# Recurrent, convolution, attention and FFN layers of a hybrid model step

A Trainium2 kernel in Tile, and a series of changes to it. Each change is traced through the code, then its result is given.

The kernel runs 1024 prompt columns and eight sample columns (T = 1032) through a gated linear recurrence, memory attention, a convolution module and FFNs, with D = 1024 held as eight tiles of 128 partitions. Each operand of the main matmuls is split into a high F32R part written mostly by ScalarE and a low part written by VectorE, and three passes accumulate their products in PSUM, usually over three blocks of 344 columns. The FFN builds each pair of blocks from seven products listed in `QP`, and `conv(i)` and `evac` run between products as a staged pipeline. Most SBUF tiles share the tag `s` with 38 slots, and a tile returns its slot after its last reader. The code holds no explicit semaphores: every read is ordered after the writes that stand before it in the code.

## The inputs

The reference program's inputs, by name, type and shape:

~~~text
x_prompt: float32 [1, 1024, 1024]
x_sample: float32 [8, 1, 1024]
state_lru_h: float32 [1, 8, 1024]
state_lru_conv: float32 [1, 8, 3, 1024]
state_cmod_conv: float32 [1, 8, 30, 1024]
state_ffn_conv: float32 [2, 8, 2, 3072]
cache_mem_k: float32 [2, 8, 256, 4, 256]
cache_mem_v: float32 [2, 8, 256, 4, 256]
mem_prompt: float32 [1, 256, 1024]
norm_mix: float32 [2, 1024]
norm_xa: float32 [2, 1024]
norm_ffn: float32 [2, 1024]
norm_final: float32 [1024]
lru_w_in: float32 [1, 1024, 2048]
lru_conv_w: float32 [1, 4, 1024]
lru_conv_b: float32 [1, 1024]
lru_wa: float32 [1, 4, 256, 256]
lru_ba: float32 [1, 1024]
lru_wx: float32 [1, 4, 256, 256]
lru_bx: float32 [1, 1024]
lru_lambda: float32 [1, 1024]
lru_w_out: float32 [1, 1024, 1024]
cm_w_pw1: float32 [1, 1024, 2048]
cm_b_pw1: float32 [1, 2048]
cm_dw_w: float32 [1, 31, 1024]
cm_dw_b: float32 [1, 1024]
cm_ln_g: float32 [1, 1024]
cm_ln_b: float32 [1, 1024]
cm_w_pw2: float32 [1, 1024, 1024]
mem_norm: float32 [2, 1024]
xa_w_q: float32 [2, 1024, 1024]
xa_w_kv: float32 [2, 1024, 2048]
xa_w_o: float32 [2, 1024, 1024]
ffn_w_up: float32 [2, 1024, 6144]
ffn_conv_w: float32 [2, 3, 3072]
ffn_conv_b: float32 [2, 3072]
ffn_w_down: float32 [2, 3072, 1024]
~~~

## The kernel

This version passes the check below. Parts that the changes do not touch are left out, as marked.

~~~python
from contextlib import ExitStack
import concourse.bass as bass
import concourse.tile as tile
from concourse import mybir
from concourse.masks import make_identity
from concourse._compat import with_exitstack
F32 = mybir.dt.float32
F32R = mybir.dt.float32r
AF = mybir.ActivationFunctionType
ALU = mybir.AluOpType
AX = mybir.AxisListType
PSUM = bass.MemoryType.PSUM
P = 128
D = 1024
KD = 8
NP = 1024
NS = 8
T = NP + NS
CH = 344
NCH = 3
NMEM = 256
NH = 4
HD = 256
EPS = 1e-6
ISQ = HD ** -0.5
PASSES = ((0, 0), (0, 1), (1, 0))
GS = 4
NVT = 4
JS = tuple(range(8))
JP = (4, 5, 6, 7)
DW = (6, 3)
SKEW = 1
GH = (2, 4, 5, 6)
PK = (5, 4)
TAIL = 8
GO = ((1, 3, 5, 7), (1, 3, 5, 7), (1, 4, 7))
POP = ((0,) * 8, (0, 1, 1, 2, 2, 2, 2, 2), (0, 1, 1, 2, 2, 0, 0, 0))
CM = 0
PQ = 3
WK = (0, 4, 5)
LAST = (0, 392, 776, 1032)
NSLOT = 38
NRAW = 3
NPART = 3
LOOK = 2
RAHEAD = 1
@with_exitstack
def hybrid_step(
    ctx: ExitStack,
# ... lines 50 to 52 left out
    w_kv, w_in, w_gate, w_lout, w_q, w_o, w_up, w_down, w_pw1, w_pw2,
    y_cols, o_lru_h_p, o_lru_conv_p, o_cm_p, o_ffn_p, o_mem_k, o_mem_v,
    o_lru_h_s, o_lru_conv_s, o_cm_s, o_ffn_s,
):
    nc = tc.nc
    ctx.enter_context(tc.manual_schedule())
    V, S, G, PE = nc.vector, nc.scalar, nc.gpsimd, nc.tensor
    cp = ctx.enter_context(tc.tile_pool(name="cp", bufs=1))
    sp = ctx.enter_context(tc.tile_pool(name="sp", bufs=NSLOT))
    wp = ctx.enter_context(tc.tile_pool(name="wp", bufs=1))
    pa = ctx.enter_context(tc.tile_pool(name="pa", bufs=2, space=PSUM))
    dp = ctx.enter_context(tc.tile_pool(name="dp", bufs=1, space=bass.MemoryType.DRAM))
# ... lines 65 to 68 left out
    def const(shape, name):
        return cp.tile(shape, F32, tag=name, name=name)
    def dram(shape, name):
        return dp.tile(shape, F32, tag=name, name=name)
    def slot(name, shape=None, dt=F32):
        return sp.tile(shape or [P, T], dt, tag="s", name=nm(name))
    def small(name, shape, big=False):
        return sp.tile(shape, F32, tag="mb" if big else "m", name=nm(name), bufs=3 if big else 10)
    banks = {}
    def use_banks(kind):
        if banks:
            banks["pool"].release()
        banks["pool"] = tc.alloc_tile_pool(name=nm(kind), bufs=2 if kind == "mm" else 3, space=PSUM, reuse_waits="tile")
    use_banks("mm")
    def mmt():
        return banks["pool"].tile([P, NCH, 512], F32, tag="mm", name=nm("mm"))
    def qmt():
        return banks["pool"].tile([P, 2, 512], F32, tag="qm", name=nm("qm"))
    def aux():
        return pa.tile([P, 512], F32, tag="aux", name=nm("aux"))
    def v3(t):
        return t.rearrange("p (c t) -> p c t", c=NCH)
    def act(out, in_, func=AF.Copy, **kw):
        return S.activation(out=out, in_=in_, func=func, **kw)
    def tt(e, out, a, b, op):
        return e.tensor_tensor(out=out, in0=a, in1=b, op=op)
    def stt(out, a, sc, b, op0=ALU.mult, op1=ALU.add, **kw):
        return V.scalar_tensor_tensor(out=out, in0=a, scalar=sc, in1=b, op0=op0, op1=op1, **kw)
    def bc(ap, axis, shape):
        return ap.unsqueeze(axis).to_broadcast(shape)
    def f32(ap):
        return ap.bitcast(F32)
# ... lines 101 to 113 left out
    def part_tiles(name, shape=None):
        return (slot(name + "h", shape, F32R), slot(name + "l", shape, F32R))
# ... lines 116 to 123 left out
    def parts_of(name, src, e=None):
        h, l = part_tiles(name, list(src.shape))
        act(h, src)
        tt(e or V, l, src, f32(h), ALU.subtract)
        return (h, l)
    order = []
    def w_cols(key, src, nk=KD, n=P):
        order.append((key, [P, nk, n], src))
# ... lines 132 to 135 left out
    LRU_ORDER = ["r0", "r1", "r2", "r3", "g0", "r4", "r5", "g1", "r6", "r7", "g2", "b0", "b1", "b2",
# ... lines 137 to 169 left out
    class W:
        def __init__(self, shape):
            self.n = shape[1] // 2
            half = [shape[0], self.n, *shape[2:]]
            self.h = [wp.tile(half, F32R, tag="wh", name=nm("wh"), bufs=2 * NPART) for _ in range(2)]
            self.l = [wp.tile(half, F32R, tag="wl", name=nm("wl"), bufs=2 * NPART) for _ in range(2)]
        def __getitem__(self, part):
            t = (self.h, self.l)[part]
            return lambda k: t[k // self.n][:, k % self.n]
    def load_raw(n):
        while wstate["raw"] < min(n, len(order)):
            key, shape, src = order[wstate["raw"]]
            t = wp.tile(shape, F32, tag="w", name=nm("w"), bufs=NRAW)
# ... lines 183 to 203 left out
    def getw(key, look=LOOK):
        i = wstate["cur"]
        assert order[i][0] == key, (order[i][0], key)
        prep(1 + look)
        wstate["cur"] += 1
        return wmade[i]
# ... lines 210 to 212 left out
    def pump(n=None):
        for _ in range(len(bg) if n is None else min(n, len(bg))):
            bg.pop(0)()
    def mms(ps, w, xs, ks, chunks, hooks=None, first=0, last=None, passes=(0, 1, 2)):
        last = len(xs) - 1 if last is None else last
        for k in ks:
# ... lines 219 to 224 left out
            for f in (hooks or {}).get(k, ()):
                f()
    def step(ps, w, xs, hooks=None):
        mms(ps, w, xs, range(len(xs)), range(NCH), hooks)
    def table(name, src, rows):
# ... lines 230 to 238 left out
    def ca(key, m, i=0, n=1):
        return colA[:, m, offA[key] + i:offA[key] + i + n]
    def cb_(key, m, i=0, n=1):
        return colB[:, m, offB[key] + i:offB[key] + i + n]
# ... lines 243 to 276 left out
    def kv_start(l, mem):
# ... lines 278 to 289 left out
        return kv
    def kv_cols(kv, cc, hooks=()):
        ps = mmt()
        if cc % 2 == 0:
            kv.t[cc // 2] = [slot("kvtok", [P, D]) for _ in range(2)]
        for kp in range(4):
            w = getw(("kv", kv.l, cc, kp))
            for k in (2 * kp, 2 * kp + 1):
                for t in range(2):
                    for n, (wi, xi) in enumerate(PASSES):
                        PE.matmul(ps[:, t, :], kv.memg[k // 4][xi][:, k % 4, t * P:(t + 1) * P], w[wi](k % 2),
                                  start=(k == 0 and n == 0), stop=(k == KD - 1 and n == len(PASSES) - 1))
            if kp < len(hooks):
                hooks[kp]()
        dst = kv.t[cc // 2]
        for t in range(2):
            act(dst[t][:, (cc % 2) * 512:(cc % 2 + 1) * 512], ps[:, t, :], scale=mrs[:, t:t + 1])
        if cc % 2 == 1:
            o = (o_mem_k if cc < 2 else o_mem_v)[kv.l, 0].rearrange("m h d -> m (h d)")
            for t in range(2):
                G.dma_start(out=o[t * P:(t + 1) * P, :], in_=dst[t])
                if cc == 3:
                    G.dma_start(out=kvd[kv.l][:, :, 512 + t * 256:512 + (t + 1) * 256].rearrange("h p c -> p h c"),
                                in_=dst[t].rearrange("p (h c) -> p h c", h=NH))
    def kv_kt(kv):
        kts = {}
        def unit(hf, m):
            if m == 0:
                kts[hf] = slot("KT", [P, 4, NMEM])
            a = aux()
            for d in range(2):
                for t in range(2):
                    c0 = (hf * 4 + m + d) * P
                    PE.transpose(a[:, d * 256 + t * P:d * 256 + (t + 1) * P], kv.t[0][t][:, c0:c0 + P], ident)
            V.tensor_copy(kts[hf][:, m:m + 2, :], a.rearrange("p (d t) -> p d t", d=2))
            if m == 2:
                G.dma_start(out=kvd[kv.l][2 * hf:2 * hf + 2, :, 0:512].rearrange("h p c -> p h c"),
                            in_=kts[hf].rearrange("p (h d) m -> p h (d m)", h=2))
        return [lambda hf=hf, m=m: unit(hf, m) for hf in range(2) for m in (0, 2)]
    def kv_head(l, h):
        raw = slot("kvraw", [P, D])
        nc.sync.dma_start(out=raw, in_=kvd[l][h])
        return raw
    kv0 = kv_start(0, mem)
    def norm_tile(st, m, xm, g, late=False):
        parts = None if g is None else part_tiles("xg")
        if parts:
            act(parts[0], xm, scale=g)
        if m == 0:
            st["acc"] = slot("acc")
            act(st["acc"], xm, AF.Square)
        else:
            q = slot("sq")
            act(q, xm, AF.Square)
            if late:
                st["late"] = st.get("late", []) + [q]
            else:
                tt(V, st["acc"], st["acc"], q, ALU.add)
        if parts:
            stt(parts[1], xm, g, f32(parts[0]), ALU.mult, ALU.subtract)
        return parts
    class Rms:
        def __init__(self, *accs, n=T):
            self.accs = accs
            self.n = n // 4
            self.a = self.t = None
        def add(self, acc, first, last):
            if first:
                self.a = aux()
            for g in range(4):
                PE.matmul(self.a[32 * g:32 * g + 32, 0:self.n], ones_mean[:, 0:32], acc[:, g * self.n:(g + 1) * self.n],
                          start=first, stop=last, tile_position=(0, 32 * g))
        def root(self):
            q = self.q = slot("rq", [P, self.n])
            act(q, self.a[:, 0:self.n], AF.Sqrt, bias=eps_t)
            V.reciprocal(out=q, in_=q)
        def stats(self):
            for i, acc in enumerate(self.accs):
                self.add(acc, i == 0, i == len(self.accs) - 1)
            self.root()
        def row(self, out, g):
            PE.matmul(out, ident[:, 32 * g:32 * g + 1].to_broadcast([P, P]), self.q, start=True, stop=True)
        def spread(self, *gs):
            if self.t is None:
                self.t = slot("rstd")
            for g in gs:
                a = aux()
                self.row(a[:, 0:self.n], g)
                act(self.t[:, g * self.n:(g + 1) * self.n], a[:, 0:self.n])
        def part(self, c):
            if c == 0:
                self.stats()
            else:
                self.spread(2 * c - 2, 2 * c - 1)
    def lead(st, todo, hooks={}):
        r = Rms(st["acc"])
        held = None
        for i, ((key, xs), fin) in enumerate(todo):
            ps = mmt()
            w = getw(key)
            hk = {k: list(v) for k, v in hooks.get(i, {}).items()}
            if i == 1:
                for c in range(NCH):
                    hk.setdefault(WK[c], []).insert(0, lambda c=c: r.part(c))
            step(ps, w, xs, hk)
            if i == 0:
                held = (ps, fin)
                continue
            if i == 1:
                held[1](held[0], r.t)
            fin(ps, r.t)
            pump(2 if i < len(todo) - 1 else 0)
        return r.t
    xd = [x_cols] + [dram([KD, P, T], f"xd{i}") for i in range(1, 5)]
    def spill(i, m, xm):
        S.dma_start(out=xd[i][m], in_=xm)
    def reload(i, m):
        t = slot("x")
        nc.sync.dma_start(out=t, in_=xd[i][m])
        return t
    HT = T // 2
    HC = HT // 2
    def qprod(acc, w, x, first, last):
        n = 2 * len(x[0])
        for k in range(n):
            for i, (wi, xi) in enumerate(PASSES):
                for c in range(2):
                    PE.matmul(
                        acc[:, c, 0:HC], w[wi][:, k, :], x[xi][k // 2][:, k % 2, c * HC:(c + 1) * HC],
                        start=first and k == 0 and i == 0, stop=last and k == n - 1 and i == len(PASSES) - 1,
                        skip_group_check=True)
    def hv(t):
        return t.rearrange("p (c t) -> p c t", c=2)
    class Quarters:
        def __init__(self):
            self.y = {}
            self.t = {}
            self.ops = {n: ([None, None], [None, None]) for n in ("b11", "t1", "t2", "b21", "t3", "b22", "t4")}
        def tile(self, m, xm, g):
            for hf in range(2):
                if m % 2 == 0:
# ... lines 431 to 443 left out
        def high(self, n, i):
            h = self.ops[n][0]
            h[i] = slot(n + "h", [P, 2, HT], F32R)
            act(h[i], self.src(n, i))
        def low(self, n, i):
            h, l = self.ops[n]
            l[i] = slot(n + "l", [P, 2, HT], F32R)
            tt(V, l[i], self.src(n, i), f32(h[i]), ALU.subtract)
# ... lines 452 to 454 left out
    QP = {"P1": ("a", "b11", True, False), "P6": ("b", "t2", True, False), "P2": ("a", "b21", False, True),
          "P7": ("b", "t3", False, False), "P5": ("c", "t1", True, False), "P4": ("b", "t4", False, True),
          "P3": ("c", "b22", False, True)}
    QFIRST = ((0, "P1"), (0, "P5"), (1, "P1"), (0, "P2"), (1, "P2"), (0, "P6"), (1, "P6"), (0, "P7"), (1, "P7"),
              (0, "P4"), (0, "P3"), (1, "P4"), (1, "P5"), (2, "P1"), (1, "P3"))
    QLAST = ("P5", "P1", "P6", "P2", "P7", "P4", "P3")
# ... lines 461 to 463 left out
    class QWeights:
        SUM = {"P5": 1, "P6": 2, "P7": 3, "P3": 4}
        def __init__(self, pairs, seq):
            self.pairs, self.seq = pairs, seq
            self.sums, self.made, self.slots = {}, {}, {}
# ... lines 469 to 474 left out
        def fetch(self):
            while self.left.get(self.done) == 0:
                self.done += 1
            load_raw(min(self.done + NRAW, self.base + 2 * len(self.pairs)))
# ... lines 479 to 507 left out
        def high(self, n):
            if n < len(self.seq):
                w = self.made[n] = (wp.tile([P, 4, P], F32R, tag="wh", name=nm("wh"), bufs=2 * NPART),
                                    wp.tile([P, 4, P], F32R, tag="wl", name=nm("wl"), bufs=2 * NPART))
                act(w[0], self.src(n))
        def low(self, n):
            if n < len(self.seq):
                w = self.made[n]
                tt(V, w[1], self.src(n), f32(w[0]), ALU.subtract)
# ... lines 517 to 524 left out
    def x_tile(m):
        xg.append(norm_tile(st, m, xt[m], ca("mix", m, 0)))
# ... lines 527 to 543 left out
    tt(V, sc_[:, 4, :], sc_[:, 1, :], sc_[:, 4, :], ALU.subtract)
    V.reciprocal(out=sc_[:, 5, :], in_=sc_[:, 2, :])
    tt(V, sc_[:, 4, :], sc_[:, 4, :], sc_[:, 5, :], ALU.mult)
    tt(V, sc_[:, 3, :], sc_[:, 3, :], sc_[:, 4, :], ALU.add)
    V.tensor_scalar(out=sc_[:, 5, :], in0=lam, scalar1=-1.0, scalar2=0.0, op0=ALU.mult, op1=ALU.max)
    tt(V, sc_[:, 3, :], sc_[:, 3, :], sc_[:, 5, :], ALU.add)
    V.tensor_scalar(out=c8[:, 0, :], in0=sc_[:, 3, :], scalar1=8.0, scalar2=None, op0=ALU.mult)
# ... lines 551 to 556 left out
    lstash = const([P, KD, 20], "lstash")
    xl, sgm, yl = {}, {}, {}
    def conv_taps(out, src, taps, n):
        for s_, w in taps:
            stt(out[:, s_:n], src[:, 0:n - s_], w, out[:, s_:n])
    late = []
    def flush():
        while late:
            late.pop(0)()
    def rec_fin(j):
        def fin(ps, rstd, mid=None):
            r = slot("rec")
            tt(V, v3(r), ps[:, :, 0:CH], v3(rstd), ALU.mult)
            if mid:
                mid()
            V.tensor_copy(lstash[:, j, 0:11], r[:, NP - 3:T])
            c = slot("cv")
            V.tensor_scalar(out=c, in0=r, scalar1=ca("cw", j, 3), scalar2=ca("cb", j), op0=ALU.mult, op1=ALU.add)
            conv_taps(c, r, [(1, ca("cw", j, 2)), (2, ca("cw", j, 1)), (3, ca("cw", j, 0))], NP)
            tt(V, c[:, NP:T], c[:, NP:T], lru_s[:, j, :], ALU.add)
            yl[j] = c
            late.append(lambda: xl.update({j: parts_of("xl", c)}))
        return fin
    def gate_hooks(b):
        w = getw(("gates", b), look=0)
        hk = {}
        for n in range(4):
            i, d = n // 2, n % 2
            def unit(i=i, d=d):
                j = 2 * b + d
                ps = mmt()
                step(ps, [lambda k, n=n: w[n](i)[:, k, d * P:(d + 1) * P] for n in range(2)], [xl[2 * b], xl[2 * b + 1]])
                s = slot("sg")
                act(v3(s), ps[:, :, 0:CH], AF.Sigmoid, bias=ca("ba" if i == 0 else "bx", j))
                sgm[(i, j)] = s
            hk[GH[n]] = [unit]
        return hk
    def lru_chain(b):
        js = (2 * b, 2 * b + 1)
        a, a2 = {}, {}
        def one():
            for j in js:
                a[j] = slot("a")
                th = sgm[(0, j)]
                act(a[j], th, AF.Exp, scale=c8[:, 1, j:j + 1])
                act(th, th, AF.Tanh, scale=c8[:, 0, j:j + 1])
                a2[j] = slot("a2")
                act(a2[j], a[j], AF.Square)
        def two():
            for j in js:
                th = sgm[(0, j)]
                stt(th, a2[j], 1.0, th, ALU.add, ALU.mult)
            for j in js:
                act(sgm[(0, j)], sgm[(0, j)], AF.Sqrt)
        def three():
            for j in js:
                u = sgm[(1, j)]
                tt(V, u, u, yl[j], ALU.mult)
                tt(V, u, u, sgm[(0, j)], ALU.mult)
            for j in js:
                u, y = sgm[(1, j)], yl[j]
                V.tensor_tensor_scan(out=y[:, 0:NP], data0=a[j][:, 0:NP], data1=u[:, 0:NP], initial=0.0,
                                     op0=ALU.mult, op1=ALU.add)
                tt(V, y[:, NP:T], a[j][:, NP:T], ca("sth", j, 0, NS), ALU.mult)
                tt(V, y[:, NP:T], y[:, NP:T], u[:, NP:T], ALU.add)
                V.tensor_copy(lstash[:, j, 11:20], y[:, NP - 1:T])
        return [one, two, three]
    op = {}
    def gate_fin(j):
        def fin(ps, rstd, mid=None):
            g = slot("gate")
            tt(V, v3(g), ps[:, :, 0:CH], v3(rstd), ALU.mult)
            if mid:
                mid()
            act(g, g, AF.Gelu_apprx_tanh)
            def rest():
                tt(V, g, g, yl[j], ALU.mult)
                op[j] = parts_of("op", g)
            late.append(rest)
        return fin
    wstate["skew"] = 1
    rstd = lead(st, [(("r0", xg), rec_fin(0)), (("r1", xg), rec_fin(1))])
    o = [n for n in LRU_ORDER[2:]]
    pieces = []
    while o:
        n = o.pop(0)
        w = getw(n)
        hk, blk = None, None
        if o and o[0][0] == "g":
            blk = int(o.pop(0)[1])
            hk = gate_hooks(blk)
        if len(pieces) == 1:
# ... lines 649 to 662 left out
    def out_proj(key, ops, g, src, dst, done=(), hooks={}, pair=None, quarters=None, qw=None):
        st = {}
        xg = []
        xs = [reload(src, 0), reload(src, 1)]
        if pair:
            done = [mmt(), mmt()]
            w = [getw(key + (0,), look=1), getw(key + (1,), look=0)]
            for k in range(KD):
                pair(k)
                if k == PQ:
                    prep(1)
                for n in ((0, 2), (1,)):
                    for m in range(2):
                        mms(done[m], w[m], ops, [k], range(NCH), last=KD - 1 if n == (1,) else KD, passes=n)
        for m in range(KD):
            if m < len(done) and done[m] is not None:
                ps = done[m]
            else:
                ps = mmt()
                step(ps, getw(key + (m,)), ops, hooks.get(m))
            xm = xs[m]
            tt(V, v3(xm), ps[:, :, 0:CH], v3(xm), ALU.add)
            if quarters:
                quarters.tile(m, xm, g(m))
                norm_tile(st, m, xm, None, m > 5)
            else:
                xg.append(norm_tile(st, m, xm, g(m)))
            spill(dst, m, xm)
            if m + 2 < KD:
                xs.append(reload(src, m + 2))
            if not quarters:
                continue
            if m in (1, 3):
                quarters.sum("t1", m // 2)
                quarters.high("b11", m // 2)
            if m in (2, 4):
                quarters.low("b11", m // 2 - 1)
                quarters.split("t1", m // 2 - 1)
            if m == 5:
                qw.fetch()
                for n in range(1, 5):
                    qw.sum(0, n)
                qw.high(0)
                qw.low(0)
                quarters.sum("t2", 0)
                quarters.split("b21", 0)
            if m == 6:
                late = mmt()
                step(late, getw(key + (7,)), ops, hooks.get(7))
                done = [None] * 7 + [late]
                for n in range(1, 4):
                    qw.high(n)
                    qw.low(n)
                qw.fetch()
                quarters.high("t2", 0)
            if m == 7:
                quarters.low("t2", 0)
                quarters.sum("t2", 1)
                quarters.split("b21", 1)
        return st, quarters or xg
# ... lines 723 to 742 left out
    def attention(l, st, xg, g_next, src, dst, hooks=None):
# ... lines 744 to 749 left out
        class Head:
            def __init__(self, h):
                self.h = h
                self.raw = kv_head(l, h)
                self.mx, self.p, self.PT, self.x2 = {}, {}, {}, {}
# ... lines 755 to 759 left out
            def S(self, i):
                a = aux()
                for t in range(2):
                    c0 = (2 * i + t) * P
                    for n, (qi, ki) in enumerate(PASSES):
                        for d in range(2):
                            PE.matmul(a[:, t * 256:(t + 1) * 256], q[2 * self.h + d][qi][:, c0:c0 + P],
                                      self.kv[ki][:, d * 256:(d + 1) * 256],
                                      start=(d == 0 and n == 0), stop=(d == 1 and n == len(PASSES) - 1))
                av = a.rearrange("p (t m) -> p t m", t=2)
                mx = self.mx[i] = small("mx", [P, 4, 2])
                V.tensor_reduce(out=mx[:, 0, :], in_=av, axis=AX.X, op=ALU.max)
                V.tensor_scalar(out=mx[:, 1, :], in0=mx[:, 0, :], scalar1=-ISQ, scalar2=None, op0=ALU.mult)
                if i % 2 == 0:
                    self.pt = slot("p", [P, 4, NMEM])
                p = self.p[i] = self.pt[:, (i % 2) * 2:(i % 2) * 2 + 2, :]
                for t in range(2):
                    act(p[:, t, :], av[:, t, :], AF.Exp, scale=ISQ, bias=mx[:, 1, t:t + 1],
                        accum_out=mx[:, 2, t:t + 1])
            def N(self, i, e=G):
                mx, p = self.mx.pop(i), self.p[i]
                V.reciprocal(out=mx[:, 3, :], in_=mx[:, 2, :])
                for t in range(2):
                    e.tensor_scalar(out=p[:, t, :], in0=p[:, t, :], scalar1=mx[:, 3, t:t + 1], scalar2=0.0,
                                    op0=ALU.mult, op1=ALU.add)
            def T(self, i):
                if i % 2 == 0:
                    self.PT[i // 2] = part_tiles("PT", [P, 2, 512])
                p = self.p.pop(i)
                a = aux()
                for mc in range(2):
                    for t in range(2):
                        PE.transpose(a[:, mc * 256 + t * P:mc * 256 + (t + 1) * P], p[:, t, mc * P:(mc + 1) * P], ident)
                av = a.rearrange("p (m t) -> p m t", m=2)
                d = [x_[:, :, (i % 2) * 256:(i % 2 + 1) * 256] for x_ in self.PT[i // 2]]
                act(d[0], av)
                tt(V, d[1], av, f32(d[0]), ALU.subtract)
# ... lines 797 to 815 left out
            def X1(self):
                h = self.h
                a = aux()
                for d in range(2):
                    PE.transpose(a[0:NS, d * P:(d + 1) * P], q8.pop(2 * h + d), ident)
                qs = small("qs", [NS, HD], True)
                act(qs, a[0:NS, 0:HD])
                nc.sync.dma_start(out=qd[:, h, :], in_=qs)
                self.sT = small("sT", [P, 2, NS])
# ... lines 825 to 832 left out
            def X2q(self, b0):
                qb = self.x2[b0][0] = slot("qb", [P, 4, HD])
                nc.sync.dma_start(out=qb, in_=qd[b0:b0 + 4, self.h, :].partition_broadcast(P))
            def X2a(self, b0):
                self.X2k(b0)
                self.X2q(b0)
# ... lines 839 to 864 left out
            def X5a(self):
                self.vc = []
                for b0 in (0, 4):
                    for mc in range(2):
                        vc = slot("vc", [P, 4, HD])
                        nc.sync.dma_start(out=vc, in_=cache_mem_v[l, b0:b0 + 4, mc * P:(mc + 1) * P, self.h, :]
                                          .rearrange("b m d -> m b d"))
                        self.vc.append((b0, mc, vc))
# ... lines 873 to 887 left out
        def q_fin(m):
            def fin(ps, rstd):
                t = slot("qf")
                tt(V, v3(t), ps[:, :, 0:CH], v3(rstd), ALU.mult)
# ... lines 892 to 899 left out
        H = {}
# ... lines 901 to 931 left out
        for m in range(KD):
# ... lines 933 to 939 left out
            if m == 1:
                hk = {3: [lambda: H.update({0: Head(0)})], 7: [lambda: H[0].KVh(), lambda: H[0].KVl()]}
                hk = merge({WK[c]: [lambda c=c: r.part(c)] for c in range(NCH)}, hk)
            step(ps, w, xg, hk)
            if m == 0:
# ... lines 945 to 951 left out
        def o_load(m):
            nc.sync.dma_start(out=raws[m][:, 0:NP], in_=od[m])
        def o_hi(m):
            o[m] = ops[m] = part_tiles("o")
            act(o[m][0][:, 0:NP], raws[m][:, 0:NP])
        def o_lo(m):
            h, lo = o[m]
            tt(V, lo[:, 0:NP], raws[m][:, 0:NP], f32(h)[:, 0:NP], ALU.subtract)
        def run(ps, w, *ks):
            for k in ks:
                mms(ps, w, ops, (k,), (0, 1), first=4, last=7)
        o_load(0)
        o_load(1)
        f.X2k(0)
        ps0 = mmt()
        w0 = getw(("o", l, 0), look=0)
        ops = [o.get(m) for m in range(KD)]
        e.Vp(1, 1)
        run(ps0, w0, 4)
        ps1 = mmt()
        w1 = getw(("o", l, 1), look=0)
        run(ps1, w1, 4)
        f.X1()
        f.S(0)
        o_load(2)
        o_load(3)
        f.X2q(0)
        f.X2a(4)
        f.X5a()
        run(ps0, w0, 5)
        o_hi(0)
        f.S(1)
        o_lo(0)
        run(ps1, w1, 5)
        f.N(0, V)
        e.X3()
        o_hi(1)
        f.S(2)
        o_lo(1)
        f.N(1, V)
        run(ps0, w0, 0)
        f.T(0)
        run(ps1, w1, 0)
        o_hi(2)
        f.S(3)
        o_lo(2)
        run(ps0, w0, 1)
        f.N(2, V)
        f.T(1)
        o_hi(3)
        run(ps1, w1, 1)
        o_lo(3)
        e.X4()
        f.X2b(0, 0)
        f.Vp(0, 0)
# ... lines 1007 to 1055 left out
    def ffn(l, st, q, g_next, src, dst, hooks={}):
# ... lines 1057 to 1059 left out
        acc, es, gs, us, cs, left = {}, {}, {}, {}, {}, {}
        lo, hi = slice(0, HT), slice(HT, T)
        def qv(t):
            return t[:, :, 0:HC]
        def taps_of(p):
            return [cb_("fw", p % KD, l * 9 + tap * 3 + p // KD) for tap in range(3)]
        def evac(p, n):
            ps = qv(acc[(p, QP[n][0])])
            if n == "P1":
                es[p] = slot("e", [P, HT])
                act(hv(es[p]), ps)
            elif n == "P6":
                if p not in gs:
                    gs[p] = slot("g")
                tt(V, hv(gs[p][:, hi]), ps, hv(es[p]), ALU.add)
            elif n == "P2":
                if p not in gs:
                    gs[p] = slot("g")
                act(hv(gs[p][:, lo]), ps)
            elif n == "P7":
                us[p] = slot("u")
                tt(V, hv(us[p][:, hi]), ps, hv(es[p]), ALU.add)
                if p in left:
                    left.pop(p)()
            elif n == "P5":
                def fin():
                    tt(V, hv(us[p][:, hi]), ps, hv(us[p][:, hi]), ALU.add)
                if p in us:
                    fin()
                else:
                    left[p] = fin
            elif n == "P4":
                tt(V, hv(us[p][:, lo]), ps, hv(es.pop(p)), ALU.add)
            elif n == "P3":
                tt(V, hv(gs[p][:, hi]), ps, hv(gs[p][:, hi]), ALU.add)
        whole = {p: i for i, (p, n) in enumerate(seq) if n == "P3"}
        def conv(i):
            for p in range(npair):
                th, jj, k = p // KD, p % KD, i - whole[p]
                if k == 1:
                    tt(V, gs[p], gs[p], r.t, ALU.mult)
                elif k == 2:
                    G.tensor_copy(fstash[:, p, :], gs[p][:, NP - 2:T])
                    cs[p] = slot("c")
                    act(cs[p], gs[p], AF.Identity, scale=taps_of(p)[2], bias=cb_("fb", jj, l * 3 + th))
                elif k == 3:
                    conv_taps(cs[p], gs[p], [(1, taps_of(p)[1])], NP)
                elif k == 4:
                    conv_taps(cs[p], gs.pop(p), [(2, taps_of(p)[0])], NP)
                    tt(V, cs[p][:, NP:T], cs[p][:, NP:T], ffn_s[:, l, jj, :, th], ALU.add)
                    act(cs[p], cs[p], AF.Gelu_apprx_tanh)
                elif k == 6:
                    tt(V, us[p], us[p], cs.pop(p), ALU.mult)
                elif k == 7 and p >= npair - GS:
                    tt(V, us[p], us[p], r.t, ALU.mult)
                elif k == 8:
                    S.dma_start(out=ad[l][p], in_=us.pop(p))
        beside = {0: [(q.split, "t2", 1), (q.sum, "t3", 0)], 1: [(q.high, "t3", 0)], 2: [(q.low, "t3", 0)],
                  3: [(q.sum, "t3", 1)], 4: [(q.split, "t3", 1), (q.sum, "t4", 0)],
# ... lines 1119 to 1121 left out
        def a_load(t):
            raw[t] = slot("ar")
            nc.sync.dma_start(out=raw[t], in_=ad[l][t])
        def a_parts(t):
            parts[t] = parts_of("act", raw.pop(t))
        wsums = {0: [(1, 1), (1, 2)], 2: [(1, 3)], 4: [(1, 4)], 9: [(2, 1), (2, 2)], 11: [(2, 3)], 13: [(2, 4)]}
        for i, (p, n) in enumerate(seq):
            if p > 1 and i > 14 and n in ("P2", "P7", "P5"):
                if p == npair - 2:
                    wsums[i - 1 if n == "P2" else i] = {"P2": [(p + 1, 1)], "P7": [(p + 1, 2)], "P5": [(p + 1, 3)]}[n]
                    wsums[i + 1] = [(p + 1, 4)] if n == "P5" else []
                    continue
                wsums[i] = {"P2": [(p + 1, 1), (p + 1, 2)], "P7": [(p + 1, 3)], "P5": [(p + 1, 4)]}[n]
        r = Rms(st["acc"], *st["late"])
        PART = {7: 0, 9: 1, 10: 2}
        end = len(seq) - len(QP)
        qw.high(4)
        for i, (p, n) in enumerate(seq):
            where, moving, first, last = QP[n]
            s = i - end
            if first:
                acc[(p, where)] = qmt()
            qprod(acc[(p, where)], qw.made.pop(i), q.ops[moving], first, last)
            if i in PART:
                r.part(PART[i])
            qw.high(i + 5)
            qw.low(i + 4)
            if s > 3:
                evac(p, n)
            if s == 0:
                qw.close()
                a_load(0)
                a_load(1)
            elif s > 0:
# ... lines 1156 to 1160 left out
                    prep(1)
            conv(i)
            if s <= 3:
                evac(p, n)
            for k in wsums.get(i, ()):
                qw.sum(*k)
            qw.fetch()
            for f, *at in beside.get(i, ()):
                f(*at)
        use_banks("mm")
        nst, nxg = {}, []
        for gi in range(ngrp):
            a = [parts.pop(t) for t in range(gi * GS, gi * GS + GS)]
            if gi == ngrp - 1 and g_next is None:
                last_down(l, a, x)
                return
            for m in range(KD):
                ps = mmt()
                if m % 2 == 0:
# ... lines 1180 to 1184 left out
                step(ps, [lambda k, f=w[n]: f(k)[:, c0:c0 + P] for n in range(2)], a, hk)
                conv(len(seq) + gi * KD + m)
                if gi + 1 < ngrp:
                    if m < GS:
# ... lines 1189 to 1191 left out
                if gi == 0:
                    z.append(slot("z"))
                    act(v3(z[m]), ps[:, :, 0:CH])
                    continue
                if gi == ngrp - 2:
                    x.append(reload(src, m))
                d = z if gi < ngrp - 1 else x
                tt(V, v3(d[m]), ps[:, :, 0:CH], v3(d[m]), ALU.add)
                if gi == ngrp - 2:
                    tt(V, z[m], z[m], r.t, ALU.mult)
# ... lines 1202 to 1205 left out
                if gi == ngrp - 1:
                    nxg.append(norm_tile(nst, m, x[m], g_next(m)))
                    spill(dst, m, x[m])
        return nst, nxg, x
    def last_down(l, a, x):
# ... lines 1211 to 1223 left out
            wmade.append(parts)
            wstate["made"] += 1
            wstate["low"] += 1
        turn = [0]
        def bank():
            turn[0] += 1
            return aux() if turn[0] % 2 else mmt()[:, 0, :]
        def norm(r, n, acc, xs, gs):
            rs = slot("rs", [P, n])
            if r.stop == T:
                sm = []
                def short():
                    q = Rms(acc, n=n)
                    q.stats()
                    sm.append(bank())
                    for g in range(4):
                        q.row(sm[0][:, g * n // 4:(g + 1) * n // 4], g)
                    act(rs, sm[0][:, 0:n])
                def out(m):
                    xm = xs[m]
                    if m in gs:
                        tt(G, xm, xm, rs, ALU.mult)
                    else:
                        tt(V, xm, sm[0][:, 0:n], xm, ALU.mult)
                    (nc.sync, S)[m % 2].dma_start(out=y_cols[m, :, r], in_=xm)
                return [short] + [lambda m=m: out(m) for m in range(KD)]
            def stats():
                sm = bank()
                PE.matmul(sm[:, 0:n], ones_mean, acc, start=True, stop=True)
                act(rs, sm[:, 0:n], AF.Sqrt, bias=eps_t)
            def out(m):
                xm = xs[m]
                tt(G if m in gs else V, xm, xm, rs, ALU.mult)
                (nc.sync, S)[m % 2].dma_start(out=y_cols[m, :, r], in_=xm)
            return [stats, lambda: V.reciprocal(out=rs, in_=rs)] + [lambda m=m: out(m) for m in range(KD)]
        todo = []
        for c in range(NCH):
            r = slice(LAST[c], LAST[c + 1])
            n = LAST[c + 1] - LAST[c]
            acc = slot("acc", [P, n])
            q = None
            xs = []
            def part(ps, m, ks):
                for k in ks:
                    for i, (wi, xi) in enumerate(PASSES):
                        PE.matmul(ps[:, 0:n], w[m // 2][wi](k)[:, (m % 2) * P:(m % 2 + 1) * P], a[k][xi][:, r],
                                  start=(k == 0 and i == 0), stop=(k == GS - 1 and i == len(PASSES) - 1))
            begun = []
            if c == 0:
                for m in range(2):
                    begun.append(bank())
                    part(begun[m], m, range(GS - 1))
            for m in range(KD):
                if m < len(begun):
                    ps = begun[m]
                    part(ps, m, (GS - 1,))
                else:
                    ps = bank()
                    part(ps, m, range(GS))
                xm = slot("xc", [P, n])
                xs.append(xm)
                tt(V, xm, ps[:, 0:n], x[m][:, r], ALU.add)
# ... lines 1286 to 1381 left out
    def b_fin(j):
        def fin(ps, rstd):
            sg = sgs[j] = slot("sg")
            tt(V, v3(sg), ps[:, :, 0:CH], v3(rstd), ALU.mult)
# ... lines 1386 to 1388 left out
    def a_fin(j):
        def fin(ps, rstd):
            g = slot("glu")
            tt(V, v3(g), ps[:, :, 0:CH], v3(rstd), ALU.mult)
# ... lines 1393 to 1415 left out
    def mean_add(j):
# ... lines 1417 to 1419 left out
        m = slot("accm") if accm[1] is None else accm[1]
        tt(V, m, accm[0], cc[j], ALU.add)
        accm[0] = accm[1] = m
    def tick():
# ... lines 1424 to 1435 left out
    def tail(n):
        for _ in range(n):
            more = sum(len(c) for c in dve)
            dve_work(1)
            if adds and (len(adds) > 1 or not more):
                adds.pop(0)()
    mean = slot("mean")
    accv, z = {}, []
    def mean_of(c):
        a = aux()
        PE.matmul(a[:, 0:CH], ones_mean, accm[0][:, c * CH:(c + 1) * CH], start=True, stop=True)
        act(mean[:, c * CH:(c + 1) * CH], a[:, 0:CH])
    def centre(i):
        if i < KD:
            tt(V, cc[i], cc[i], mean, ALU.subtract)
        j = i - 1
        if 0 <= j < KD:
            accv[j] = slot("accv")
            act(accv[j], cc[j], AF.Square)
    def z_step(s):
        j = s - 2
        if 0 <= j < KD:
            tt(V, z[j][1], cc[j], f32(z[j][0]), ALU.subtract)
        if s < KD:
            tt(V, cc[s], cc[s], r[0].t, ALU.mult)
        j = s - 1
        if 0 <= j < KD:
            act(cc[j], cc[j], AF.Silu, scale=cb_("lng", j), bias=cb_("lnb", j))
            z.append(part_tiles("z"))
            act(z[j][0], cc[j])
    tail(TAIL)
    kv_cols(kv1, 0, [lambda: tail(2), lambda: tail(2), lambda: tail(2), lambda: tail(300)])
    def ahead(*fs):
        def run():
            prep(1 + LOOK)
            for f in fs:
                f()
        return run
    def cen(*i):
        return ahead(*[lambda j=j: centre(j) for j in i])
    def aft(*i):
        return lambda: [centre(j) for j in i]
    CC = (aft, cen)[CM]
    kv_cols(kv1, 1, [ahead(lambda: [mean_of(c) for c in range(NCH)]), CC(0, 1), CC(2, 3), CC(4, 5)])
    r = []
    def rms_start():
        r.append(Rms(*[accv[j] for j in range(KD)]))
        r[0].stats()
    kt = kv_kt(kv1)
    kv_cols(kv1, 2, [CC(6, 7), CC(8), lambda: (kt[0](), kt[1]()), rms_start])
    kv_cols(kv1, 3, [lambda: (r[0].spread(0, 1, 2, 3), kt[2]()), lambda: (kt[3](), z_step(0)), lambda: z_step(1)])
    z_step(2)
    z_step(3)
    st, xg = out_proj(("pw2",), z, lambda m: cb_("xa", m, 1), 3, 4, pair=lambda k: z_step(k + 4))
    cm_states_out()
    st, xg = attention(1, st, xg, lambda m: cb_("ffn", m, 1), 4, 1)
    ffn(1, st, xg, None, 1, None)
    banks["pool"].release()
_OUTS = [
    (KD, P, T), (1, 1, D), (1, 1, 3, D), (1, 1, 30, D), (2, 1, 2, 3 * D),
    (2, 1, NMEM, NH, HD), (2, 1, NMEM, NH, HD), (1, NS, D), (1, NS, 3, D), (1, NS, 30, D), (2, NS, 2, 3 * D),
]
_ROWS_A = (("mix", 2), ("cw", 4), ("cb", 1), ("ba", 1), ("bx", 1), ("lam", 1), ("stc", 24), ("sth", 8))
_ROWS_B = (("cmb", 2), ("dw", 31), ("dwb", 1), ("lng", 1), ("lnb", 1), ("xa", 2), ("ffn", 2), ("fin", 1),
           ("fw", 18), ("fb", 6))
def _lay_out(i):
    import numpy as np
    def cols(*rows):
        r = np.concatenate([np.reshape(a, (-1, D)) for a in rows])
        return r.reshape(-1, KD, P).transpose(2, 1, 0)
# ... lines 1506 to 1513 left out
    out = dict(
        x_cols=np.concatenate([w["x_prompt"][0], w["x_sample"][:, 0]]).T.reshape(KD, P, T),
        mem_cols=w["mem_prompt"][0].T.reshape(2, 4, P, NMEM).transpose(0, 2, 1, 3),
        cols_m=cols(w["mem_norm"]),
        cols_a=cols(w["norm_mix"], w["lru_conv_w"], w["lru_conv_b"], w["lru_ba"], w["lru_bx"], w["lru_lambda"],
                    w["state_lru_conv"], w["state_lru_h"]),
        cols_b=cols(w["cm_b_pw1"], w["cm_dw_w"], w["cm_dw_b"], w["cm_ln_g"], w["cm_ln_b"], w["norm_xa"],
                    w["norm_ffn"], w["norm_final"], w["ffn_conv_w"], w["ffn_conv_b"]),
        cols_f=cols(w["state_ffn_conv"]),
# ... lines 1523 to 1536 left out
def kernel(**inputs):
# ... lines 1538 to 1542 left out
    for name, a in _lay_out(inputs).items():
        arrays[f"in_{name}_dram"] = a
        args.append(nc.dram_tensor(f"in_{name}_dram", a.shape, mybir.dt.from_np(a.dtype), kind="ExternalInput").ap())
    for i, shape in enumerate(_OUTS):
        args.append(nc.dram_tensor(f"out_{i}_dram", shape, F32, kind="ExternalOutput").ap())
# ... lines 1548 to 1552 left out
~~~

## The check

Each version is built for the chip and then run in the instruction-level simulator with its race detector on. The run must end, and the outputs must be finite and agree with the reference within bounds. A version can fail by a data race (a PSUM bank conflict among them), a semaphore race, a deadlock, NaN or inf, wrong values, a read of memory that it has not written, or a refusal by the build. The simulator fills memory that was never written with NaN and refuses most reads of bytes that still belong to an earlier tile. Tile gives a tile its slot at its first write; tiles of one tag take their slots in the order in which the code first writes them, while other ready work may be reordered; a deadlock over slots is found when the kernel is built.

## Change 1, to the kernel above

~~~diff
--- before.py
+++ after.py
@@ -37,7 +37,7 @@
 POP = ((0,) * 8, (0, 1, 1, 2, 2, 2, 2, 2), (0, 1, 1, 2, 2, 0, 0, 0))
 CM = 0
 PQ = 3
-WK = (0, 4, 5)
+WK = (0, 1, 2)
 LAST = (0, 392, 776, 1032)
 NSLOT = 38
 NRAW = 3
@@ -349,38 +349,35 @@
             stt(parts[1], xm, g, f32(parts[0]), ALU.mult, ALU.subtract)
         return parts
     class Rms:
-        def __init__(self, *accs, n=T):
+        def __init__(self, *accs):
             self.accs = accs
-            self.n = n // 4
-            self.a = self.t = None
-        def add(self, acc, first, last):
-            if first:
-                self.a = aux()
-            for g in range(4):
-                PE.matmul(self.a[32 * g:32 * g + 32, 0:self.n], ones_mean[:, 0:32], acc[:, g * self.n:(g + 1) * self.n],
-                          start=first, stop=last, tile_position=(0, 32 * g))
-        def root(self):
-            q = self.q = slot("rq", [P, self.n])
-            act(q, self.a[:, 0:self.n], AF.Sqrt, bias=eps_t)
-            V.reciprocal(out=q, in_=q)
-        def stats(self):
+            self.t = slot("rstd")
+        def part(self, c):
+            cols = slice(c * CH, (c + 1) * CH)
+            a = aux()
             for i, acc in enumerate(self.accs):
-                self.add(acc, i == 0, i == len(self.accs) - 1)
-            self.root()
-        def row(self, out, g):
-            PE.matmul(out, ident[:, 32 * g:32 * g + 1].to_broadcast([P, P]), self.q, start=True, stop=True)
-        def spread(self, *gs):
-            if self.t is None:
-                self.t = slot("rstd")
-            for g in gs:
-                a = aux()
-                self.row(a[:, 0:self.n], g)
-                act(self.t[:, g * self.n:(g + 1) * self.n], a[:, 0:self.n])
-        def part(self, c):
-            if c == 0:
-                self.stats()
-            else:
-                self.spread(2 * c - 2, 2 * c - 1)
+                PE.matmul(a[:, 0:CH], ones_mean, acc[:, cols], start=(i == 0), stop=(i == len(self.accs) - 1))
+            act(self.t[:, cols], a[:, 0:CH], AF.Sqrt, bias=eps_t)
+            V.reciprocal(out=self.t[:, cols], in_=self.t[:, cols])
+    def small_rsqrt(accs, n):
+        a = aux()
+        nt = -(-n // P)
+        for j in range(nt):
+            w = min(P, n - j * P)
+            for i, acc in enumerate(accs):
+                PE.matmul(a[0:w, j:j + 1], acc[:, j * P:j * P + w], ones_mean[:, 0:1],
+                          start=(i == 0), stop=(i == len(accs) - 1))
+        t = small("rq", [P, 32])
+        for j0, j1, w in ((0, n // P, P), (n // P, nt, n % P)):
+            if j1 > j0:
+                act(t[0:w, j0:j1], a[0:w, j0:j1], AF.Sqrt, bias=eps_t[0:w])
+                V.reciprocal(out=t[0:w, j0:j1], in_=t[0:w, j0:j1])
+        return t
+    def spread(dst, t, n, j0=0):
+        for j in range(-(-n // P)):
+            w = min(P, n - j * P)
+            PE.matmul(dst[:, j * P:j * P + w], t[0:w, j0 + j:j0 + j + 1].to_broadcast([w, P]), ident[0:w, 0:w],
+                      start=True, stop=True)
     def lead(st, todo, hooks={}):
         r = Rms(st["acc"])
         held = None
@@ -1092,7 +1089,7 @@
                 tt(V, hv(us[p][:, lo]), ps, hv(es.pop(p)), ALU.add)
             elif n == "P3":
                 tt(V, hv(gs[p][:, hi]), ps, hv(gs[p][:, hi]), ALU.add)
-        whole = {p: i for i, (p, n) in enumerate(seq) if n == "P3"}
+        whole = {p: max(i, 11) for i, (p, n) in enumerate(seq) if n == "P3"}
         def conv(i):
             for p in range(npair):
                 th, jj, k = p // KD, p % KD, i - whole[p]
@@ -1132,8 +1129,7 @@
                     wsums[i + 1] = [(p + 1, 4)] if n == "P5" else []
                     continue
                 wsums[i] = {"P2": [(p + 1, 1), (p + 1, 2)], "P7": [(p + 1, 3)], "P5": [(p + 1, 4)]}[n]
-        r = Rms(st["acc"], *st["late"])
-        PART = {7: 0, 9: 1, 10: 2}
+        r = Rms(st["acc"])
         end = len(seq) - len(QP)
         qw.high(4)
         for i, (p, n) in enumerate(seq):
@@ -1142,8 +1138,8 @@
             if first:
                 acc[(p, where)] = qmt()
             qprod(acc[(p, where)], qw.made.pop(i), q.ops[moving], first, last)
-            if i in PART:
-                r.part(PART[i])
+            if i in (10, 11, 12):
+                r.part(i - 10)
             qw.high(i + 5)
             qw.low(i + 4)
             if s > 3:
@@ -1167,6 +1163,8 @@
             qw.fetch()
             for f, *at in beside.get(i, ()):
                 f(*at)
+            if i in (6, 7):
+                tt(V, st["acc"], st["acc"], st["late"][i - 6], ALU.add)
         use_banks("mm")
         nst, nxg = {}, []
         for gi in range(ngrp):
@@ -1233,11 +1231,9 @@
             if r.stop == T:
                 sm = []
                 def short():
-                    q = Rms(acc, n=n)
-                    q.stats()
+                    rq = small_rsqrt((acc,), n)
                     sm.append(bank())
-                    for g in range(4):
-                        q.row(sm[0][:, g * n // 4:(g + 1) * n // 4], g)
+                    spread(sm[0], rq, n)
                     act(rs, sm[0][:, 0:n])
                 def out(m):
                     xm = xs[m]
@@ -1452,12 +1448,15 @@
         if 0 <= j < KD:
             accv[j] = slot("accv")
             act(accv[j], cc[j], AF.Square)
+        j = i - 2
+        if 2 <= j < KD:
+            tt(V, accv[j % 2], accv[j % 2], accv.pop(j), ALU.add)
     def z_step(s):
         j = s - 2
         if 0 <= j < KD:
             tt(V, z[j][1], cc[j], f32(z[j][0]), ALU.subtract)
         if s < KD:
-            tt(V, cc[s], cc[s], r[0].t, ALU.mult)
+            tt(V, cc[s], cc[s], r[0], ALU.mult)
         j = s - 1
         if 0 <= j < KD:
             act(cc[j], cc[j], AF.Silu, scale=cb_("lng", j), bias=cb_("lnb", j))
@@ -1478,12 +1477,20 @@
     CC = (aft, cen)[CM]
     kv_cols(kv1, 1, [ahead(lambda: [mean_of(c) for c in range(NCH)]), CC(0, 1), CC(2, 3), CC(4, 5)])
     r = []
+    rq = []
     def rms_start():
-        r.append(Rms(*[accv[j] for j in range(KD)]))
-        r[0].stats()
+        rq.append(small_rsqrt((accv[0], accv[1]), T))
+    def rms_spread(c):
+        if c == 0:
+            r.append(slot("rstd"))
+        a = aux()
+        n = min(512, T - c * 512)
+        spread(a, rq[0], n, 4 * c)
+        act(r[0][:, c * 512:c * 512 + n], a[:, 0:n])
     kt = kv_kt(kv1)
-    kv_cols(kv1, 2, [CC(6, 7), CC(8), lambda: (kt[0](), kt[1]()), rms_start])
-    kv_cols(kv1, 3, [lambda: (r[0].spread(0, 1, 2, 3), kt[2]()), lambda: (kt[3](), z_step(0)), lambda: z_step(1)])
+    kv_cols(kv1, 2, [CC(6, 7), CC(8, 9), lambda: (kt[0](), kt[1]()), rms_start])
+    rms_spread(0)
+    kv_cols(kv1, 3, [lambda: (rms_spread(1), rms_spread(2), kt[2](), kt[3]()), lambda: z_step(0), lambda: z_step(1)])
     z_step(2)
     z_step(3)
     st, xg = out_proj(("pw2",), z, lambda m: cb_("xa", m, 1), 3, 4, pair=lambda k: z_step(k + 4))
~~~

The change computes each `Rms` over full 344-column blocks, adds `small_rsqrt` and `spread` for the last column block and the conv-module norm, folds the `accv` squares into two tiles, and moves the FFN's `r.part` calls. Two things are to be checked: whether `r.t` is completely written before `conv` multiplies by it, and whether `spread` returns every value of `small_rsqrt` to its own column.

Step `i` of the FFN loop issues `r.part(i - 10)` for `i` of 10, 11 and 12, ahead of `conv(i)` in the same step. The calls write columns 0:344, 344:688 and 688:1032, which is all of T. `st["acc"]` has taken both late tiles by the end of step 7. `max(i, 11)` holds every `whole[p]` at 11 or more, so the first multiply, at `k == 1`, falls in step 12 or later, behind `r.part(2)`. It depends on all three writes.

In `small_rsqrt`, `acc[:, j * P:j * P + w]` is stationary, so column `j * P + k` lands in `a[k, j]`. The Trainium skill's PSUM page says that a starting matmul clears written bits, not data, so finished columns stand. `spread` multiplies by `ident[0:w, 0:w]` and puts `t[k, j0 + j]` at `dst[:, j * P + k]` on all partitions. `rms_spread` uses `j0` of 0, 4 and 8 for 512, 512 and 8 columns; the last norm has two full columns from `j0` 0. Each value returns to its own column.

Verdict: it passes the check.

Result: the version passed the check.

## Change 2, on top of change 1

This one passes the check and is taken as given; a later change starts from it.

~~~diff
--- before.py
+++ after.py
@@ -593,6 +593,9 @@
         a, a2 = {}, {}
         def one():
             for j in js:
+                y = yl[j] = slot("y")
+                tt(G, y, f32(xl[j][0]), f32(xl[j][1]), ALU.add)
+                tt(G, sgm[(1, j)], sgm[(1, j)], y, ALU.mult)
                 a[j] = slot("a")
                 th = sgm[(0, j)]
                 act(a[j], th, AF.Exp, scale=c8[:, 1, j:j + 1])
@@ -608,7 +611,6 @@
         def three():
             for j in js:
                 u = sgm[(1, j)]
-                tt(V, u, u, yl[j], ALU.mult)
                 tt(V, u, u, sgm[(0, j)], ALU.mult)
             for j in js:
                 u, y = sgm[(1, j)], yl[j]
@@ -1138,8 +1140,8 @@
             if first:
                 acc[(p, where)] = qmt()
             qprod(acc[(p, where)], qw.made.pop(i), q.ops[moving], first, last)
-            if i in (10, 11, 12):
-                r.part(i - 10)
+            if i in (9, 10, 11):
+                r.part(i - 9)
             qw.high(i + 5)
             qw.low(i + 4)
             if s > 3:
~~~

## Change 3, on top of change 2

~~~diff
--- before.py
+++ after.py
@@ -593,9 +593,6 @@
         a, a2 = {}, {}
         def one():
             for j in js:
-                y = yl[j] = slot("y")
-                tt(G, y, f32(xl[j][0]), f32(xl[j][1]), ALU.add)
-                tt(G, sgm[(1, j)], sgm[(1, j)], y, ALU.mult)
                 a[j] = slot("a")
                 th = sgm[(0, j)]
                 act(a[j], th, AF.Exp, scale=c8[:, 1, j:j + 1])
@@ -611,6 +608,7 @@
         def three():
             for j in js:
                 u = sgm[(1, j)]
+                tt(V, u, u, yl[j], ALU.mult)
                 tt(V, u, u, sgm[(0, j)], ALU.mult)
             for j in js:
                 u, y = sgm[(1, j)], yl[j]
~~~

The change takes the GpSimd rebuild of `yl[j]` and the multiply of `sgm[(1, j)]` out of `one` and puts a VectorE multiply by `yl[j]` back into `three`. Two things are to be checked: whether `yl[j]` is bound to the convolution's output when `three` reads it, and whether the tile it names can keep its slot until then without a circular wait.

`rec_fin` in the version it starts from still sets `yl[j] = c`, after the `tensor_scalar`, the three taps and the add of the sample columns. With the rebuild gone from `one`, nothing rebinds `yl[j]`. `parts_of` only reads `c`. The first loop of `three` multiplies `u` by `yl[j]` for both `j`, and only the second loop lets the scan write over that tile. `u` therefore takes the complete convolution output, and takes it once.

`c` now lives from `rec_fin` to `rest`, while the `xl` pair ends with the gate matmuls. In `one`, two `c` tiles and four `a` and `a2` tiles make six, the same peak as with the `y` tiles. `rec_fin`, `gate_hooks`, `lru_chain` and `gate_fin` now hold exactly the tiles and lifetimes of the printed kernel, which builds with 38 slots. Under tag `s` the phase differs only in `Rms`: the printed one takes `rq` and `rstd`, this one only `rstd`. No first write meets more live tiles than there, so none needs `c` to be released before `rest`.

Verdict: it passes the check.

Result: the version passed the check.

## Change 4, to the kernel above

~~~diff
--- before.py
+++ after.py
@@ -611,7 +611,6 @@
         def three():
             for j in js:
                 u = sgm[(1, j)]
-                tt(V, u, u, yl[j], ALU.mult)
                 tt(V, u, u, sgm[(0, j)], ALU.mult)
             for j in js:
                 u, y = sgm[(1, j)], yl[j]
@@ -972,6 +971,7 @@
         w1 = getw(("o", l, 1), look=0)
         run(ps1, w1, 4)
         f.X1()
+        o_hi(0)
         f.S(0)
         o_load(2)
         o_load(3)
~~~

The change removes the multiply of `u` by `yl[j]` from `three` and adds a call of `o_hi(0)` ahead of `f.S(0)`, leaving the later call in place. Two things are to be checked: whether both tiles that `ops[0]` names are written before `run` reads them, and whether `u` holds the full gated input when the scan reads it.

Each `o_hi(0)` binds a fresh pair, `o[m] = ops[m] = part_tiles("o")`, and writes columns 0:NP of its high tile from `raws[0]`, which `o_load(0)` filled earlier. The added call writes the first pair's high tile. Until the second call `run` only takes `k` of 4 and 5, so nothing reads that pair, and its low tile never asks for a slot. The second call rebinds `ops[0]`, and `o_lo(0)` then writes the low tile of the new pair. `run(ps0, w0, 0)` comes after both, so it reads written tiles.

In `three`, `u = sgm[(1, j)]` is the sigmoid that a unit of `gate_hooks` wrote. The only multiply of `u` left is `tt(V, u, u, sgm[(0, j)], ALU.mult)`. No other printed line brings `yl[j]` into `u`, and the scan uses `y = yl[j]` only as its output.

The recurrence thus accumulates the product of the gates without the convolution output. The states in `lstash[:, j, 11:20]`, the products in `rest` and all layers behind `out_proj` are computed from the wrong input.

Verdict: it gives wrong values.

Result: the version gave wrong values.

~~~text
output 0 (1, 1024, 1024): relative error 1.402e+00 (under 2e-2 is asked for); farthest at (0, 704, 187): 14.081541061401367 for -27.608135223388672
output 1 (8, 1, 1024): relative error 8.535e-01 (under 2e-2 is asked for); farthest at (2, 0, 30): -8.114357948303223 for 12.589773178100586
output 2 (1, 1, 1024): relative error 1.845e+00 (under 2e-2 is asked for); farthest at (0, 0, 30): 11.785074234008789 for -11.243895530700684
output 3 (1, 1, 3, 1024): relative error 2.734e-06 (under 2e-2 is asked for); farthest at (0, 0, 0, 678): -14.647439002990723 for -14.647503852844238
output 4 (1, 1, 30, 1024): relative error 1.439e+00 (under 2e-2 is asked for); farthest at (0, 0, 18, 44): -0.0030252288561314344 for 23.644046783447266
[cut]
~~~
